# A change to a kernel

A Trainium2 kernel in Tile for eight cores. Each change is traced through the code before it is run; then its result is given, and at the end why.

## The inputs

From the reference program:

~~~python
D_MODEL = 1024
BATCH = 1
SEQ = 512
DEPTH = 2
HEAD_DIM = 64
MIX_WIDTH = D_MODEL
ATT_Q_HEADS = (MIX_WIDTH // 2) // HEAD_DIM
ATT_KV_HEADS = 2
ATT_GROUP = ATT_Q_HEADS // ATT_KV_HEADS
ATT_WIDTH = ATT_Q_HEADS * HEAD_DIM
ATT_KV_WIDTH = ATT_KV_HEADS * HEAD_DIM
WINDOW = 128
BLOCK = 128
RWKV_HEADS = (MIX_WIDTH // 4) // HEAD_DIM
RWKV_WIDTH = RWKV_HEADS * HEAD_DIM
DECAY_LORA = 64
ICLR_LORA = 64
GATE_LORA = 128
RWKV_GN_EPS = 64e-5
CONV_WIDTH = MIX_WIDTH - ATT_WIDTH - RWKV_WIDTH
CONV_K = 3
ATT_PROJ_WIDTH = ATT_WIDTH + 2 * ATT_KV_WIDTH
RWKV_SIZES = (RWKV_WIDTH, RWKV_WIDTH, RWKV_WIDTH, DECAY_LORA, ICLR_LORA, GATE_LORA)
RWKV_PROJ_WIDTH = 3 * RWKV_WIDTH + DECAY_LORA + ICLR_LORA + GATE_LORA
CONV_PROJ_WIDTH = 3 * CONV_WIDTH
PROJ_WIDTH = ATT_PROJ_WIDTH + RWKV_PROJ_WIDTH + CONV_PROJ_WIDTH
D_FF = 2816
N_MOD = 9
EPS = 1e-6
kernel_name = "hymba_style_hybrid_swa_rwkv7_shortconv_macaron_adaln"
_drawn_inputs = setup_float32
def setup_float32(seed: int = 0) -> dict:
    key = jax.random.key(0)
    ks = iter(jax.random.split(key, 32))
    nrm = lambda shape, s: jax.random.normal(next(ks), shape, jnp.float32) * s
    L, D = DEPTH, D_MODEL
    return {
        'x': nrm((BATCH, SEQ, D), 1.0),
        'c': nrm((BATCH, D), 1.0),
        'w_ada': nrm((L, D, N_MOD * D), 0.1 * D ** -0.5),
        'b_ada': nrm((L, N_MOD * D), 0.01),
        'g_ffn1': 1.0 + nrm((L, D), 0.05),
        'w_ffn1_in': nrm((L, D, 2 * D_FF), D ** -0.5),
        'w_ffn1_out': nrm((L, D_FF, D), D_FF ** -0.5),
        'g_mix': 1.0 + nrm((L, D), 0.05),
        'w_mix_in': nrm((L, D, PROJ_WIDTH), D ** -0.5),
        'w_mix_out': nrm((L, MIX_WIDTH, D), MIX_WIDTH ** -0.5),
        'att_q_gain': 1.0 + nrm((L, HEAD_DIM), 0.05),
        'att_k_gain': 1.0 + nrm((L, HEAD_DIM), 0.05),
        'att_sinks': nrm((L, ATT_Q_HEADS), 1.0),
        'rwkv_mu': jax.random.uniform(next(ks), (L, RWKV_PROJ_WIDTH), jnp.float32),
        'rwkv_w0': jax.random.uniform(next(ks), (L, RWKV_WIDTH), jnp.float32, -6.0, -1.0),
        'rwkv_w_w2': nrm((L, DECAY_LORA, RWKV_WIDTH), 0.1 * DECAY_LORA ** -0.5),
        'rwkv_a0': nrm((L, RWKV_WIDTH), 0.1),
        'rwkv_a_w2': nrm((L, ICLR_LORA, RWKV_WIDTH), 0.1 * ICLR_LORA ** -0.5),
        'rwkv_g_w2': nrm((L, GATE_LORA, RWKV_WIDTH), GATE_LORA ** -0.5),
        'rwkv_k_k': 1.0 + nrm((L, RWKV_WIDTH), 0.1),
        'rwkv_k_a': 1.0 + nrm((L, RWKV_WIDTH), 0.1),
        'rwkv_r_k': nrm((L, RWKV_HEADS, HEAD_DIM), 0.1),
        'rwkv_gn_w': 1.0 + nrm((L, RWKV_WIDTH), 0.05),
        'rwkv_gn_b': nrm((L, RWKV_WIDTH), 0.01),
        'conv_w': nrm((L, CONV_K, CONV_WIDTH), CONV_K ** -0.5),
        'g_ffn2': 1.0 + nrm((L, D), 0.05),
        'w_ffn2_in': nrm((L, D, 2 * D_FF), D ** -0.5),
        'w_ffn2_out': nrm((L, D_FF, D), D_FF ** -0.5),
    }
def setup_float32(seed=0):
    import zlib
    import numpy as np
    out = dict(_drawn_inputs(seed))
    spreads = {}
    factors = {'att_q_gain': 6.777,
     'att_k_gain': 7.327,
     'att_sinks': 12.419,
     'rwkv_w_w2': 8.0,
     'rwkv_a0': 3.526,
     'rwkv_a_w2': 3.645,
     'rwkv_gn_w': 3.338,
     'rwkv_gn_b': 8.0}
    for name, (base, spread) in spreads.items():
        noise = np.random.default_rng([zlib.crc32(name.encode()), seed]).standard_normal(out[name].shape)
        drawn = base * np.exp(spread * noise) if base else spread * noise
        out[name] = __import__('jax').numpy.asarray(drawn.astype(out[name].dtype))
    for name, factor in factors.items():
        out[name] = (out[name] * factor).astype(out[name].dtype)
    return out
def setup_inputs():
    return {k: jnp.asarray(v).astype(jnp.bfloat16) for k, v in setup_float32(0).items()}
~~~

## The kernel

This version passes the check below.

~~~python
from concourse import mybir
import concourse.bass as bass
from concourse.masks import make_identity
BF = mybir.dt.bfloat16
F32 = mybir.dt.float32
FH = mybir.dt.float16
I32 = mybir.dt.int32
ALU = mybir.AluOpType
AF = mybir.ActivationFunctionType
EPS = 1e-6
GN_EPS = 64e-5
NEG = -1e30
E05 = 0.6065306597126334
RSK, RS1, RS0 = 7.091169937227611, -3.334380736793054, 4.997306299611438
NP = 4
TOK = 512 // NP
OWN = TOK // 8
WB = 2
def input_shard_spec():
    return {}
def kernel(tc, ins, outs):
    nc = tc.nc
    V, S, T, Pl = nc.vector, nc.scalar, nc.tensor, nc.gpsimd
    r = nc.sync.partition_id()
    ra = nc.scalar.partition_id()
    head = r // 2
    kvh = r // 4
    oth = r + 1 - 2 * (r % 2)
    ds = bass.ds
    SYNC = mybir.DependencyInfo(mybir.DependencyClass.Sync, mybir.DependencyReason.DATA)
    hist = []
    small = []
    limit = [800000]
    def load(dst, src, nbytes, after=None):
        if not nbytes and after is None:
            nc.scalar.dma_start(dst, src)
            return
        i = nc.sync.dma_start(dst, src)
        for q in small[:2]:
            nc.sync.dma_start(*q)
        del small[:2]
        if after:
            tc.add_manual_dep(i.ins, after.ins.name, SYNC, reason="window")
        tot = 0
        for (j, b) in reversed(hist):
            tot += b
            if tot >= limit[0]:
                tc.add_manual_dep(i.ins, j.ins.name, SYNC, reason="pace")
                break
        hist.append((i, nbytes))
    import contextlib
    st = contextlib.ExitStack()
    with st, tc.block(name="body", schedule_with_timeline_sim=True):
        wp = st.enter_context(tc.sbuf_pool(name="wts", bufs=1))
        wp2 = st.enter_context(tc.sbuf_pool(name="wts2", bufs=2))
        cp = st.enter_context(tc.sbuf_pool(name="consts", bufs=1))
        wk = st.enter_context(tc.sbuf_pool(name="work", bufs=WB))
        ps2 = st.enter_context(tc.psum_pool(name="ps2", bufs=2))
        ps1 = st.enter_context(tc.psum_pool(name="ps1", bufs=1))
        def bank(tag, dt=F32, n=512):
            return (ps1 if tag in ("mm", "at") else ps2).tile([128, n], dt, name=tag)
        def wv(name, l):
            return ins[name][l].rearrange("(kt p) c -> p kt c", p=128)
        fin, fout, wmi, wmo = {}, {}, {}, {}
        def load_ffn_in(l, f, after=None):
            fin[l, f] = wp2.tile([128, 8, 704], BF, name="fin")
            wi = wv(f"w_ffn{f}_in", l)
            for k in range(2):
                for g in range(2):
                    load(fin[l, f][:, 4 * k:4 * k + 4, g * 352:(g + 1) * 352], wi[:, 4 * k:4 * k + 4, ds(r * 352 + g * 2816, 352)], 360448, after)
        def load_ffn_out(l, f, after=None):
            w = ins[f"w_ffn{f}_out"]
            fout[l, f] = wp2.tile([128, 3, 1024], BF, name="fout")
            for a in range(2):
                load(fout[l, f][:, a, :], w[l, ds(r * 352 + 128 * a, 128), :], 262144, after)
            Pl.memset(fout[l, f][0:32, 2, :], 0.0)
            load(fout[l, f][32:128, 2, :], w[l, ds(r * 352 + 256, 96), :], 196608, after)
        def load_mix(l, after=None):
            w = wmi[l] = wp.tile([128, 8, 736], BF, name=f"wmi{l}")
            s = wv("w_mix_in", l)
            def piece(dst, n, off):
                load(w[:, :, dst:dst + n], s[:, :, off if isinstance(off, slice) else ds(off, n)], 2048 * n * (2 if n < 256 else 1), after)
            piece(128, 64, head * 64 + 1024)
            piece(192, 64, head * 64 + 768)
            piece(256, 256, slice(1536, 1792))
            piece(512, 64, kvh * 64 + 640)
            piece(576, 32, r * 32 + 1280)
            piece(608, 32, oth * 32 + 1280)
            piece(0, 64, r * 64)
            piece(64, 64, kvh * 64 + 512)
            piece(640, 32, r * 32 + 1792)
            piece(672, 32, r * 32 + 2048)
            piece(704, 32, r * 32 + 2304)
            o = wmo[l] = wp.tile([128, 1024], BF, name=f"wmo{l}")
            load(o[0:64, :], ins["w_mix_out"][l, ds(r * 64, 64), :], 131072, after)
            load(o[64:96, :], ins["w_mix_out"][l, ds(r * 32 + 512, 32), :], 65536, after)
            load(o[96:128, :], ins["w_mix_out"][l, ds(r * 32 + 768, 32), :], 65536, after)
        vrow1 = cp.tile([128, 128], BF, name="vrow1")
        vrow2 = cp.tile([72, 128], BF, name="vrow2")
        vrow3 = cp.tile([32, 128], BF, name="vrow3")
        Pl.memset(vrow3[:], 0.0)
        kp = lambda ap: ap.rearrange("l (k p) -> (l k) p", p=128)
        warm = cp.tile([128, 1], F32, name="warm")
        V.memset(warm[:], 0.0)
        S.activation(warm[:], warm[:], AF.Tanh)
        crow = cp.tile([8, 128], BF, name="crow")
        nc.sync.dma_start(crow[:], kp(ins["c"][:, :]))
        wada = [wp.tile([128, 8, 1152], BF, name="wada")]
        for k in range(2):
            load(wada[0][:, 4 * k:4 * k + 4, 0:384], wv("w_ada", 0)[:, 4 * k:4 * k + 4, ds(r * 384, 384)], 393216)
        xo = wk.tile([128, 1024], BF, name="ho")
        for p in range(NP):
            load(xo[p * OWN:(p + 1) * OWN, :], ins["x"][0, ds(ra * OWN + p * TOK, OWN), :], 0)
        small.append((vrow1[0:8, :], kp(ins["c"][:, :])))
        small.append((vrow1[8:24, :], kp(ins["g_ffn1"][:, :])))
        small.append((vrow1[56:128, :], kp(ins["b_ada"][0:1, :])))
        small.append((vrow1[24:40, :], kp(ins["g_mix"][:, :])))
        small.append((vrow1[40:56, :], kp(ins["g_ffn2"][:, :])))
        mu = ins["rwkv_mu"]
        small.append((vrow3[0:2, 0:64], mu[:, ds(head * 64 + 256, 64)]))
        small.append((vrow3[0:2, 64:128], mu[:, ds(head * 64, 64)]))
        small.append((vrow3[2:4, :], mu[:, 768:896]))
        small.append((vrow3[4:6, :], mu[:, 896:1024]))
        small.append((vrow3[6:8, 64:96], mu[:, ds(r * 32 + 512, 32)]))
        small.append((vrow3[6:8, 96:128], mu[:, ds(oth * 32 + 512, 32)]))
        small.append((vrow3[8:10, 0:64], ins["rwkv_w0"][:, ds(head * 64, 64)]))
        small.append((vrow3[8:10, 64:128], ins["rwkv_a0"][:, ds(head * 64, 64)]))
        small.append((vrow3[10:12, 0:64], ins["rwkv_k_k"][:, ds(head * 64, 64)]))
        small.append((vrow3[12:14, 0:64], ins["rwkv_k_a"][:, ds(head * 64, 64)]))
        small.append((vrow3[14:16, 0:64], ins["rwkv_r_k"].rearrange("l h d -> l (h d)")[:, ds(head * 64, 64)]))
        small.append((vrow3[16:18, 0:32], ins["rwkv_gn_w"][:, ds(r * 32, 32)]))
        small.append((vrow3[18:20, 0:32], ins["rwkv_gn_b"][:, ds(r * 32, 32)]))
        small.append((vrow3[20:26, 0:32], ins["conv_w"].rearrange("l k c -> (l k) c")[:, ds(r * 32, 32)]))
        small.append((vrow3[26:28, 0:64], ins["att_q_gain"][:, :]))
        small.append((vrow3[28:30, 0:64], ins["att_k_gain"][:, :]))
        sinkb = cp.tile([128, 2], BF, name="sinkb")
        small.append((sinkb[:], ins["att_sinks"][:, ds(r, 1)].rearrange("l o -> o l").to_broadcast([128, 2])))
        w3 = cp.tile([128, 2, 128], BF, name="w3")
        V.memset(w3[:], 0.0)
        small.append((w3[0:64, :, 0:64], ins["rwkv_w_w2"].rearrange("l k c -> k l c")[:, :, ds(head * 64, 64)]))
        small.append((w3[64:128, :, 64:128], ins["rwkv_a_w2"].rearrange("l k c -> k l c")[:, :, ds(head * 64, 64)]))
        wg2 = cp.tile([128, 2, 32], BF, name="wg2")
        small.append((wg2[:], ins["rwkv_g_w2"].rearrange("l k c -> k l c")[:, :, ds(r * 32, 32)]))
        load_ffn_in(0, 1)
        load_ffn_out(0, 1)
        for k in range(4):
            load(wada[0][:, 2 * k:2 * k + 2, 384:1152], wv("w_ada", 0)[:, 2 * k:2 * k + 2, ds(r * 768 + 3072, 768)], 393216)
        load_mix(0)
        def load_later(after):
            load(vrow2[:], kp(ins["b_ada"][1:2, :]), 0, after)
            load_ffn_in(0, 2, after)
            load_ffn_out(0, 2, after)
            wada.append(wp.tile([128, 8, 1152], BF, name="wada"))
            for q in range(4):
                load(wada[1][:, 2 * q:2 * q + 2, :], wv("w_ada", 1)[:, 2 * q:2 * q + 2, ds(r * 1152, 1152)], 589824, after)
            load_ffn_in(1, 1, after)
            load_ffn_out(1, 1, after)
            load_mix(1, after)
        ident = cp.tile([128, 128], BF, name="ident")
        make_identity(nc, ident[:])
        identh = cp.tile([128, 128], FH, name="identh")
        V.tensor_copy(identh[:], ident[:])
        identf = cp.tile([128, 128], F32, name="identf")
        V.tensor_copy(identf[:], ident[:])
        nident = cp.tile([64, 64], BF, name="nident")
        V.tensor_scalar(nident[:], ident[0:64, 0:64], -1.0, None, op0=ALU.mult)
        onesD = cp.tile([128, 128], BF, name="onesD")
        V.memset(onesD[:], 1.0 / 1024.0)
        ones1 = cp.tile([128, 64], BF, name="ones1")
        V.memset(ones1[:], 1.0)
        onesf = cp.tile([128, 128], F32, name="onesf")
        V.memset(onesf[:], 1.0)
        blk2 = cp.tile([128, 2], BF, name="blk2")
        V.memset(blk2[:], 0.0)
        V.memset(blk2[0:64, 0:1], 1.0 / 64.0)
        V.memset(blk2[64:128, 1:2], 1.0 / 64.0)
        zcol = cp.tile([128, 4], F32, name="zcol")
        V.memset(zcol[:], 0.0)
        maskS = cp.tile([128, 256], BF, name="maskS")
        Pl.memset(maskS[:], 0.0)
        Pl.affine_select(out=maskS[:, 0:128], in_=maskS[:, 0:128], pattern=[[1, 128]], compare_op=ALU.is_gt,
                         fill=NEG, base=0, channel_multiplier=-1)
        Pl.affine_select(out=maskS[:, 128:256], in_=maskS[:, 128:256], pattern=[[-1, 128]], compare_op=ALU.is_ge,
                         fill=NEG, base=0, channel_multiplier=1)
        maskA = cp.tile([128, 256], F32, name="maskA")
        Pl.memset(maskA[:, 0:128], -1.0)
        Pl.memset(maskA[:, 128:256], 1.0)
        Pl.affine_select(out=maskA[:, 0:128], in_=maskA[:, 0:128], pattern=[[1, 128]], compare_op=ALU.is_gt,
                         fill=0.0, base=0, channel_multiplier=-1)
        Pl.affine_select(out=maskA[:, 128:256], in_=maskA[:, 128:256], pattern=[[1, 128]], compare_op=ALU.is_ge,
                         fill=0.0, base=0, channel_multiplier=-1)
        Pl.memset(maskA[0:64, 64:128], 0.0)
        Pl.memset(maskA[0:64, 192:256], 0.0)
        scm = cp.tile([64, 256], F32, name="scm")
        V.memset(scm[:], 1.0)
        for q in range(4):
            V.memset(scm[:, 64 * q:64 * q + 1], 0.0)
        bk2 = [cp.tile([128, 2, 2, 128], FH, name=f"bk2_{p}") for p in range(2)]
        for p in range(2):
            Pl.memset(bk2[p][:], 0.0)
        eps65 = cp.tile([64, 2, 4, 65], F32, name="eP65")
        V.memset(eps65[:], 1.0)
        mhalf = cp.tile([128, 1], F32, name="mhalf")
        V.memset(mhalf[:], -0.5)
        def rsqrt(x, shape, nm):
            sl = (slice(0, shape[0]),) + tuple(slice(0, s) for s in shape[1:])
            y = wk.tile([128] + shape[1:], F32, name=f"rsy_{nm}")[sl]
            t = wk.tile([128] + shape[1:], F32, name=f"rst_{nm}")[sl]
            if nm in ('g0', 'g1'):
                Pl.tensor_tensor(y, x, mhalf[sl[0]].to_broadcast(shape), op=ALU.pow)
                return y
            ti = wk.tile([128] + shape[1:], I32, name=f"rsi_{nm}")[sl]
            V.tensor_scalar(ti, x.bitcast(I32), 1, None, op0=ALU.arith_shift_right)
            V.tensor_scalar(y.bitcast(I32), ti, -1.0, 1597463007.0, op0=ALU.mult, op1=ALU.add)
            V.tensor_tensor(t, y, y, op=ALU.mult)
            V.tensor_tensor(t, t, x, op=ALU.mult)
            V.scalar_tensor_tensor(t, t, RS1, t, op0=ALU.add, op1=ALU.mult)
            V.scalar_tensor_tensor(y, t, RS0, y, op0=ALU.add, op1=ALU.mult)
            return y
        cT = cp.tile([128, 8], BF, name="cT")
        cth = cp.tile([128, 8], F32, name="cth")
        pcr = bank("at", BF, 1024)
        T.transpose(pcr[:, 0:8], crow[:], ident[0:8, 0:8])
        ccol = cp.tile([128, 8], F32, name="ccol")
        V.tensor_copy(ccol[:], pcr[:, 0:8])
        S.activation(cth[:], ccol[:], AF.Tanh, scale=0.5)
        V.scalar_tensor_tensor(cth[:], cth[:], 1.0, ccol[:], op0=ALU.add, op1=ALU.mult)
        V.tensor_scalar(cT[:], cth[:], 0.5, None, op0=ALU.mult)
        hres = [cp.tile([128, 8, OWN], F32, name=f"hres{p}") for p in range(NP)]
        px = bank("pj", BF, 1024)
        for kt in range(8):
            T.transpose(px[:, kt * 64:(kt + 1) * 64], xo[0:64, kt * 128:(kt + 1) * 128], ident[0:64, 0:64])
        xT = cp.tile([128, 8, 64], F32, name="xT")
        V.tensor_copy(xT[:].rearrange("p a b -> p (a b)"), px[:, 0:512])
        agb = [cp.tile([128, 8, 8, OWN], FH, name=f"agb{p}") for p in range(NP)]
        rsb = [cp.tile([128, 8, TOK], FH, name=f"rsb{p}") for p in range(NP)]
        snd = [cp.tile([128, 8, 8, OWN], FH, name=f"snd{p}") for p in range(NP)]
        hnb = [cp.tile([128, TOK], FH, name=f"hnb{p}") for p in range(NP)]
        mb = [cp.tile([128, 8, n], F32, name=f"mb{i}") for i, n in enumerate((3, 6, 9))]
        NS = 13 * NP + 3
        cc = st.enter_context(tc.collective(
            replica_groups=[list(range(8))],
            shared_outs=[t[:] for t in (*agb, *rsb, *mb)], sems=NS))
        sems = list(cc.sems)
        def gather(dst, src, pat="R p f -> S p R f"):
            s = sems.pop(0)
            n = cc.remote_dma_broadcast_einops(dst, src, remote_sem=s, repeat=pat)
            cc.wait_inc(s, n, acquire=[dst])
        def a2a(p):
            s = sems.pop(0)
            n = cc.remote_dma_broadcast_einops(rsb[p][:], snd[p][:].rearrange("p s a b -> p s (a b)"), remote_sem=s,
                                               rearrange="R p S f -> S p R f")
            cc.wait_inc(s, n, acquire=[rsb[p][:]])
        def ag(p):
            gather(agb[p][:].rearrange("p r a b -> p r (a b)"), hnb[p][:])
        def mod_part(l, c0, n, i):
            ps = bank("at")
            for j in range(n):
                for k in range(8):
                    T.matmul(ps[:, j:j + 1], wada[l][:, k, c0 + j * 128:c0 + (j + 1) * 128], cT[:, k:k + 1],
                             start=(k == 0), stop=(k == 7))
            ms = cp.tile([128, n], F32, name=f"ms{i}")
            V.tensor_copy(ms[:], ps[:, 0:n])
            gather(mb[i][:], ms[:])
        mods = {}
        def mod_cols(l, kind, m, sc, g):
            o = cp.tile([128, 8], F32, name=f"mod{l}_{m}")
            i, base = (2, 0) if l else ((0, 0) if m < 3 else (1, 24))
            src = mb[i][:].rearrange("p a b -> p (a b)")[:, m * 8 - base:m * 8 - base + 8]
            b = vT1[:, 56 + m * 8:64 + m * 8] if l == 0 else vT2[:, m * 8:m * 8 + 8]
            V.tensor_tensor(o[:], src, b, op=ALU.add)
            if kind == 1:
                V.scalar_tensor_tensor(o[:], o[:], 1.0, g, op0=ALU.add, op1=ALU.mult)
            if kind == 2:
                V.tensor_scalar(o[:], o[:], sc, sc, op0=ALU.mult, op1=ALU.add)
            mods[l, m] = o
        def mod_ready(l, ms):
            for m in ms:
                f = m // 3
                g = vT1[:, 8 + 16 * f + 8 * l:16 + 16 * f + 8 * l]
                mod_cols(l, m % 3, m, 1.0 if f == 1 else 0.25, g)
        def norm(p, l, f):
            G, Sh = mods[l, 3 * f + 1], mods[l, 3 * f]
            h = hres[p]
            sq = wk.tile([128, 8, OWN], BF, name="nsq")
            S.activation(sq[:], h[:], AF.Square)
            hg = wk.tile([128, 8, OWN], F32, name="nhg")
            V.tensor_tensor(hg[:], h[:], G[:].unsqueeze(2).to_broadcast([128, 8, OWN]), op=ALU.mult)
            ps = bank("mm")
            for kt in range(8):
                T.matmul(ps[:, 0:OWN], onesD[:], sq[:, kt, :], start=(kt == 0), stop=(kt == 7))
            x = wk.tile([128, OWN], F32, name="nx")
            V.tensor_scalar(x[:], ps[:, 0:OWN], EPS, RSK, op0=ALU.add, op1=ALU.mult)
            y = rsqrt(x[:], [128, OWN], "n")
            V.tensor_tensor(hg[:], hg[:], y.unsqueeze(1).to_broadcast([128, 8, OWN]), op=ALU.mult)
            V.tensor_tensor(hnb[p][:].rearrange("p (a b) -> p a b", b=OWN), hg[:],
                            Sh[:].unsqueeze(2).to_broadcast([128, 8, OWN]), op=ALU.add)
        def red(p, gate):
            ps = bank("mm")
            for R in range(8):
                T.matmul(ps[:, 0:TOK], ident[:], rsb[p][:, R, :], start=(R == 0), stop=(R == 7))
            t = wk.tile([128, 8, OWN], F32, name="redt")
            V.tensor_tensor(t[:], ps[:, 0:TOK].rearrange("p (a b) -> p a b", b=OWN),
                            gate[:].unsqueeze(2).to_broadcast([128, 8, OWN]), op=ALU.mult)
            V.tensor_tensor(hres[p][:], hres[p][:], t[:], op=ALU.add)
        def out_proj(p, mms, tag, split=False):
            for h in range(2):
                ps = bank(tag)
                for j in range(4):
                    kt = 4 * h + j
                    for i, (w, a) in enumerate(mms):
                        T.matmul(ps[:, j * TOK:(j + 1) * TOK], w[:, kt * 128:(kt + 1) * 128], a, start=(i == 0), stop=(i == len(mms) - 1))
                dst = snd[p][:, :, 4 * h:4 * h + 4, :].rearrange("p s k t -> p k s t")
                src = ps[:].rearrange("p (k s t) -> p k s t", s=8, t=OWN)
                if split and h:
                    V.tensor_copy(dst, src)
                else:
                    S.activation(dst, src, AF.Copy)
            a2a(p)
        def ffn(p, l, f, middle=None):
            wi, wo = fin[l, f], fout[l, f]
            tag = "rw1" if p % 2 and (f, p) != (2, 1) else "pj"
            pgu = [bank(tag), bank(tag)]
            for g in range(2):
                for m in range(3):
                    lo = g * 352 + (m * 128 if m < 2 else 224)
                    for kt in range(8):
                        last = T.matmul(pgu[g][:, m * TOK:(m + 1) * TOK].rearrange("p (s t) -> p s t", t=OWN),
                                        wi[:, kt, lo:lo + 128], agb[p][:, :, kt, :], start=(kt == 0), stop=(kt == 7))
            th = wk.tile([128, 3 * TOK], F32, name="fth")
            act = wk.tile([128, 3 * TOK], FH, name="fact")
            S.activation(th[:], pgu[0][:, 0:3 * TOK], AF.Tanh, scale=0.5)
            V.scalar_tensor_tensor(th[:], th[:], 1.0, pgu[0][:, 0:3 * TOK], op0=ALU.add, op1=ALU.mult)
            V.tensor_tensor(act[:], th[:], pgu[1][:, 0:3 * TOK], op=ALU.mult)
            if middle:
                middle(last)
            out_proj(p, [(wo[:, m, :], act[:, m * TOK:(m + 1) * TOK]) for m in range(3)], "rw0", split=(l == 1 and f == 2 and p == 3))
        carry, outs_mix, mixes, pins = {}, {}, {}, {}
        NOSYNC = mybir.DependencyInfo(mybir.DependencyClass.NoSync, mybir.DependencyReason.DATA)
        def mix(P, l, window=None):
            w = wmi[l]
            rw = f"rw{P}"
            c0 = 256 * P
            blk = lambda t, b: t[:, 128 * b:128 * b + 128]
            def proj(ps, p, lo, n):
                for kt in range(8):
                    o = T.matmul(ps[0:n].rearrange("p (s t) -> p s t", t=OWN), w[:, kt, lo:lo + n],
                                 agb[p][:, :, kt, :], start=(kt == 0), stop=(kt == 7))
                return o
            for b in range(2):
                pA = bank("pj")
                for i in (1, 0, 3, 2):
                    o = proj(pA[:, i * 128:(i + 1) * 128], 2 * P + b, (128, 256, 384, 512)[i], 128)
                S.activation(raw[:, :, 1 + c0 + 128 * b:129 + c0 + 128 * b], pA[:].rearrange("p (a t) -> p a t", t=128), AF.Copy)
            if window:
                window(o)
            m1 = bank("pj")
            m2 = bank("pj")
            for i, d in ((1, m1[:, 256:512]), (0, m1[:, 0:256]), (2, m2[:, 0:256])):
                T.matmul(d, dmu[:, l, i, 0, :], raw[:, i, 1 + c0:257 + c0], start=True, stop=False)
                T.matmul(d, dmu[:, l, i, 1, :], raw[:, i, c0:256 + c0], start=False, stop=True)
            for b in range(2):
                d, t0 = m2[:, 256 + 128 * b:384 + 128 * b], c0 + 128 * b
                T.matmul(d, raw[:, 3, 1 + t0:129 + t0], dmu[:, l, 3, 0, :], start=True, stop=False)
                T.matmul(d, raw[:, 3, t0:128 + t0], dmu[:, l, 3, 1, :], start=False, stop=True)
            P3 = wk.tile([128, 256], FH, name="P3")
            S.activation(P3[0:64, :], m1[0:64, 256:512], AF.Tanh)
            S.activation(P3[64:128, :], m1[64:128, 256:512], AF.Copy)
            kkc = vT3[0:64, 10 + l:11 + l]
            ps3 = bank(rw)
            T.matmul(ps3[:, 0:256], w3[:, l, :], P3[:], start=True, stop=True)
            th3 = wk.tile([128, 256], F32, name="th3")
            S.activation(th3[:], ps3[:, 0:256], AF.Tanh, scale=0.5, bias=hwa[:, l:l + 1])
            P2 = wk.tile([64, 2, 256], FH, name="P2")
            S.activation(P2[:, 0, :], m1[0:64, 0:256], AF.Copy)
            S.activation(P2[:, 1, :], m1[64:128, 0:256], AF.Copy)
            kr_, rr_ = P2[:, 0, :], P2[:, 1, :]
            sqk = wk.tile([64, 256], BF, name="sqk")
            S.activation(sqk[:], kr_, AF.Square, scale=kkc)
            for b in range(2):
                T.matmul(ps3[:, 256 + b:257 + b], blk(sqk, b), ones1[0:64, 0:1], start=True, stop=True)
            lw = wk.tile([64, 256], F32, name="lw")
            V.tensor_scalar(lw[:], th3[0:64, :], -0.5 * E05, -0.5 * E05, op0=ALU.mult, op1=ALU.add)
            cum = wk.tile([64, 256], F32, name="cum")
            V.tensor_tensor_scan(cum[:], scm[:], lw[:], 0.0, ALU.mult, ALU.add)
            ch = lambda t: t.rearrange("p (c t) -> p c t", t=64)
            eP = eps65[:, P]
            iP = wk.tile([64, 256], F32, name="iP")
            S.activation(iP[:], cum[:], AF.Exp, scale=-1.0)
            S.activation(eP[:, :, 1:65], ch(cum[:]), AF.Exp)
            ka = wk.tile([64, 2, 256], FH, name="ka")
            V.tensor_scalar(ka[:, 0, :], th3[64:128, :], hkk[:, l:l + 1], hkk[:, l:l + 1], op0=ALU.mult, op1=ALU.add)
            V.tensor_scalar(ka[:, 1, :], th3[64:128, :], hka[:, l:l + 1], oka[:, l:l + 1], op0=ALU.mult, op1=ALU.add)
            V.tensor_tensor(ka[:], ka[:], kr_.unsqueeze(1).to_broadcast([64, 2, 256]), op=ALU.mult)
            k2 = ka[:, 1, :]
            d2 = wk.tile([128, 2], F32, name="d2")
            V.tensor_scalar(d2[:], ps3[:, 256:258], 1e-24, None, op0=ALU.max)
            V.reciprocal(d2[:], d2[:])
            vtok = wk.tile([128, 2, 128], FH, name="vtok")
            S.activation(vtok[:].rearrange("p b c -> p (b c)"), m2[:, 256:512], AF.Copy)
            P4 = wk.tile([128, 256], FH, name="P4")
            S.activation(P4[:], m2[:, 0:256], AF.Tanh, scale=0.5)
            KR = wk.tile([64, 2, 256], BF, name="KR")
            BbKb = wk.tile([64, 2, 256], BF, name="BbKb")
            V.tensor_tensor(BbKb[:, 0, :], ka[:, 0, :], iP[:], op=ALU.mult)
            V.scalar_tensor_tensor(ch(KR[:, 0, :]), ch(kr_), kkc, eP[:, :, 0:64], op0=ALU.mult, op1=ALU.mult)
            V.tensor_tensor(BbKb[:, 1, :], ka[:, 1, :], iP[:], op=ALU.mult)
            psA = bank(rw)
            for a in range(2):
                for b in range(2):
                    T.matmul(psA[:, (2 * a + b) * 128:(2 * a + b + 1) * 128], blk(BbKb[:, a, :], b), blk(KR[:, 0, :], b),
                             start=True, stop=True)
            MS = wk.tile([128, 2, 2, 128], FH, name="MS")
            for b in range(2):
                V.scalar_tensor_tensor(MS[:, 0, b, :], psA[:, 128 * b:128 * b + 128], d2[:, b:b + 1], maskA[:, 0:128],
                                       op0=ALU.mult, op1=ALU.mult)
            V.tensor_tensor(MS[:, 1], psA[:, 256:512].rearrange("p (b c) -> p b c", c=128),
                            maskA[:, 0:128].unsqueeze(1).to_broadcast([128, 2, 128]), op=ALU.mult)
            V.tensor_tensor(ch(KR[:, 1, :]), ch(rr_), eP[:, :, 1:65], op=ALU.mult)
            rk = wk.tile([64, 256], FH, name="rk")
            Pl.tensor_tensor(rk[:], k2, rr_, op=ALU.mult)
            BK = wk.tile([64, 2, 4, 64], FH, name="BK")
            Pl.tensor_tensor(BK[:], BbKb[:].rearrange("p a (c t) -> p a c t", t=64),
                             eP[:, :, 64:65].unsqueeze(1).to_broadcast([64, 2, 4, 64]), op=ALU.mult)
            dP = wk.tile([64, 4, 64], F32, name="dP")
            pins[l, P] = Pl.tensor_tensor(dP[:], identf[0:64, 0:64].unsqueeze(1).to_broadcast([64, 4, 64]),
                             eP[:, :, 64:65].to_broadcast([64, 4, 64]), op=ALU.mult)
            pC = bank("pj")
            for b in range(2):
                proj(pC[:, 128 * b:128 * b + 128], 2 * P + b, 0, 128)
                o = proj(pC[:, 256 + 128 * b:384 + 128 * b], 2 * P + b, 640, 96)
            qk = wk.tile([128, 256], FH, name="qk")
            S.activation(qk[:], pC[:, 0:256], AF.Copy)
            csb = wk.tile([64, 256], FH, name="csb")
            S.activation(csb[:], pC[0:64, 256:512], AF.Copy)
            V.tensor_tensor(ubuf[:, 2 + c0:258 + c0], csb[32:64, :], pC[64:96, 256:512], op=ALU.mult)
            sqq = wk.tile([128, 256], BF, name="sqq")
            S.activation(sqq[:], qk[:], AF.Square)
            yall = wk.tile([128, 256], FH, name="yall")
            yield o
            kw = dict(skip_group_check=True)
            psm = bank("mm")
            T.matmul(psm[32:64, 256:512], dmu[:, l, 3, 0, 64:96], raw[:, 3, 1 + c0:257 + c0], start=True, stop=False, **kw)
            T.matmul(psm[32:64, 256:512], dmu[:, l, 3, 1, 64:96], raw[:, 3, c0:256 + c0], start=False, stop=True, **kw)
            for k in range(3):
                T.matmul(psm[0:32, 256:512], cwd[:, l, k, :], ubuf[:, c0 + k:c0 + k + 256], start=(k == 0), stop=(k == 2), **kw)
            T.matmul(psm[64:96, 0:256], wg2[:, l, :], P4[:], start=True, stop=True, **kw)
            T.matmul(psm[64:96, 256:512], rkm[:, l, :], rk[:], start=False, stop=True, **kw)
            gsb = wk.tile([32, 256], F32, name="gsb")
            S.activation(gsb[:], psm[64:96, 0:256], AF.Identity, scale=0.5, bias=hg2[:, l:l + 1])
            vf = wk.tile([32, 256], F32, name="vf")
            S.activation(vf[:], psm[32:64, 256:512], AF.Copy)
            bv = wk.tile([32, 256], F32, name="bv")
            V.tensor_tensor(bv[:], psm[64:96, 256:512], vf[:], op=ALU.mult)
            V.tensor_tensor(yall[96:128, :], psm[0:32, 256:512], csb[0:32, :], op=ALU.mult)
            yield o
            ptt = bank(rw, FH, 1024)
            for b in range(2):
                T.transpose(ptt[:, 128 * b:128 * b + 128], MS[:, 0, b, :], identh[:])
            N_ = wk.tile([128, 2, 128], FH, name="NN0")
            S.activation(N_[:].rearrange("p b c -> p (b c)"), ptt[:, 0:256], AF.Copy)
            X = bank(rw)
            for b in range(2):
                T.matmul(X[:, 128 * b:128 * b + 64], blk(KR[:, 0, :], b), nident[:], start=(b == 0), stop=True, skip_group_check=True)
                T.matmul(X[:, 128 * b + 64:128 * b + 128], MS[:, 1, b, :], vtok[:, b, 64:128], start=False, stop=True, skip_group_check=True)
            N0, N1 = [N_[:, b, :] for b in range(2)], [MS[:, 0, b, :] for b in range(2)]
            for j in range(6):
                if j < 5:
                    pN = bank(rw)
                    nn = wk.tile([128, 512], BF, name="NN")
                    for b in range(2):
                        T.matmul(pN[:, 256 + 128 * b:384 + 128 * b], N0[b], N1[b], start=True, stop=True)
                        if j < 4:
                            T.matmul(pN[:, 128 * b:128 * b + 128], N1[b], N0[b], start=True, stop=True)
                    lo_ = 0 if j < 4 else 256
                    S.activation(nn[:, lo_:512], pN[:, lo_:512], AF.Copy)
                xs = wk.tile([128, 256], BF, name="xs")
                V.tensor_copy(xs[:], X[:, 0:256])
                for b in range(2):
                    T.matmul(X[:, 128 * b:128 * b + 128], N1[b], blk(xs, b), start=False, stop=True, skip_group_check=True)
                N0, N1 = [blk(nn, b) for b in range(2)], [nn[:, 256 + 128 * b:384 + 128 * b] for b in range(2)]
            GH = wk.tile([128, 2, 128], FH, name="GH")
            for b in range(2):
                S.activation(GH[:, b, :], X[:, 128 * b:128 * b + 128], AF.Copy, scale=d2[:, b:b + 1])
            yield o
            pqk = bank("at")
            for b in range(2):
                T.matmul(pqk[:, 2 * b:2 * b + 2], blk(sqq, b), blk2[:], start=True, stop=True)
            stt = wk.tile([128, 4], F32, name="stt")
            V.tensor_scalar(stt[:], pqk[:, 0:4], EPS, RSK, op0=ALU.add, op1=ALU.mult)
            rs = rsqrt(stt[:], [128, 4], "s")
            rq8 = wk.tile([128, 4], F32, name="rq8")
            V.tensor_scalar(rq8[:], rs, 0.125, None, op0=ALU.mult)
            for b in range(2):
                dk = wk.tile([128, 128], FH, name="dk")
                V.tensor_scalar(dk[:], identh[:], rs[:, 2 * b + 1:2 * b + 2], None, op0=ALU.mult)
                T.matmul(pqk[64:128, 128 * b + 128:128 * b + 256], qkgB[:, l, :], dk[:], start=True, stop=True)
            kn = wk.tile([64, 256], FH, name="kn")
            V.tensor_tensor(kn[:], qk[64:128, :], pqk[64:128, 128:384], op=ALU.mult)
            psR = bank("at")
            for b in range(2):
                for a in range(2):
                    T.matmul(psR[:, (2 * a + b) * 128:(2 * a + b + 1) * 128], blk(BbKb[:, a, :], b), blk(KR[:, 1, :], b),
                             start=True, stop=True)
            MR = wk.tile([128, 2, 2, 128], FH, name="MR")
            V.tensor_tensor(MR[:].rearrange("p a b c -> p (a b) c"), psR[:].rearrange("p (a c) -> p a c", c=128),
                            maskA[:, 128:256].unsqueeze(1).to_broadcast([128, 4, 128]), op=ALU.mult)
            sc = bank("at")
            knp = [carry.get("kn"), kn[:, 0:128]]
            vtp = [carry.get("vtok"), vtok[:, 0, 0:64]]
            lo = [0 if P else 128, 0]
            for b in range(2):
                q, o_ = qk[0:64, 128 * b:128 * b + 128], 256 * b
                T.matmul(sc[:, o_ + lo[b]:o_ + 256], ident[:], maskS[:, lo[b]:256], start=True, stop=False)
                if lo[b] == 0:
                    T.matmul(sc[:, o_:o_ + 128], q, knp[b], start=False, stop=False)
                T.matmul(sc[:, o_ + 128:o_ + 256], q, kn[:, 128 * b:128 * b + 128], start=False, stop=True)
            nm = wk.tile([128, 2], F32, name="nm")
            if P:
                V.tensor_reduce(nm[:], sc[:].rearrange("p (b c) -> p b c", c=256), axis=mybir.AxisListType.X, op=ALU.max)
            else:
                for b in range(2):
                    V.tensor_reduce(nm[:, b:b + 1], sc[:, 256 * b + lo[b]:256 * b + 256], axis=mybir.AxisListType.X, op=ALU.max)
            V.tensor_tensor(nm[:], nm[:], rq8[:].rearrange("p (b j) -> p b j", j=2)[:, :, 0], op=ALU.mult)
            V.tensor_scalar(nm[:], nm[:], sinkf[:, l:l + 1], -1.0, op0=ALU.max, op1=ALU.mult)
            pr = wk.tile([128, 512], FH, name="pr")
            den = wk.tile([128, 2], F32, name="den")
            for b in range(2):
                sl = slice(256 * b + lo[b], 256 * b + 256)
                S.activation(pr[:, sl], sc[:, sl], AF.Exp, bias=nm[:, b:b + 1], scale=rq8[:, 2 * b:2 * b + 1], accum_out=den[:, b:b + 1])
            es = wk.tile([128, 2], F32, name="es")
            S.activation(es[:], nm[:], AF.Exp, bias=sinkf[:, l:l + 1])
            V.tensor_tensor(den[:], den[:], es[:], op=ALU.add)
            V.reciprocal(den[:], den[:])
            pTp = bank("at")
            for b in range(2):
                dn = wk.tile([128, 128], FH, name="dn")
                V.tensor_scalar(dn[:], identh[:], den[:, b:b + 1], None, op0=ALU.mult)
                for j in range(lo[b] // 128, 2):
                    c = 256 * b + 128 * j
                    T.matmul(pTp[:, c:c + 128], pr[:, c:c + 128], dn[:], start=True, stop=True)
            pT = wk.tile([128, 512], FH, name="pT")
            S.activation(pT[:, lo[0]:512], pTp[:, lo[0]:512], AF.Copy)
            psO = bank("at")
            kw = dict(skip_group_check=True)
            for b in range(2):
                o_ = psO[0:64, 128 * b:128 * b + 128]
                if lo[b] == 0:
                    T.matmul(o_, vtp[b], pT[:, 256 * b:256 * b + 128], start=True, stop=False)
                T.matmul(o_, vtok[:, b, 0:64], pT[:, 256 * b + 128:256 * b + 256], start=(lo[b] > 0), stop=True)
            S.activation(yall[0:64, :], psO[0:64, 0:256], AF.Copy)
            carry["kn"], carry["vtok"] = kn[:, 128:256], vtok[:, 1, 0:64]
            yield o
            pbk = bank(rw, FH, 1024)
            for b in range(2):
                for a in range(2):
                    T.transpose(pbk[:, 128 * b + 64 * a:128 * b + 64 * a + 64],
                                BK[:, a, 2 * b:2 * b + 2, :].rearrange("p c t -> p (c t)"), identh[0:64, 0:64])
            pbv = pbk[:, 0:256].rearrange("p (b k) -> p b k", k=128)
            S.activation(bk2[P][0:64, :, 0, :], pbv[0:64], AF.Copy)
            S.activation(bk2[P][64:128, :, 1, :], pbv[64:128], AF.Copy)
            yn = wk.tile([128, 2, 32], FH, name="yn")
            mv = wk.tile([128, 2, 2], F32, name="mv")
            xv = wk.tile([128, 2], F32, name="xv")
            Ys, ETs, Qps = [], [], []
            M = carry.get("M") if P else None
            for b in range(2):
                ps = bank(rw)
                Y, psE, psQ = ps[:, 0:64], ps[0:64, 64:192], ps[0:64, 192:320]
                psS = ps[0:64, 320:448]
                G_, H_ = GH[:, b, 0:64], GH[:, b, 64:128]
                vr, bk = vtok[:, b, 64:128], bk2[P][:, b]
                ncs = 1 if (P == 1 and b == 1) else 2
                T.matmul(Y, MR[:, 0, b, :], H_, start=True, stop=False, **kw)
                T.matmul(psE.rearrange("p (c k) -> p c k", k=64), G_, bk[:, :, 0:64], start=False, stop=True, **kw)
                T.matmul(psQ, G_, MR[:, 0, b, :], start=False, stop=True, **kw)
                for c in range(ncs):
                    o_ = psS[:, 64 * c:64 * c + 64]
                    T.matmul(o_, bk[:, c, 0:64], H_, start=False, stop=False, **kw)
                    T.matmul(o_, bk[:, c, 64:128], vr, start=False, stop=True, **kw)
                T.matmul(Y, MR[:, 1, b, :], vr, start=False, stop=True, **kw)
                ET = wk.tile([64, 2, 64], FH, name="ET")
                V.tensor_tensor(ET[:], psE.rearrange("p (c k) -> p c k", k=64), dP[:, 2 * b:2 * b + 2, :], op=ALU.add)
                Qp = wk.tile([64, 128], FH, name="Qp")
                V.tensor_tensor(Qp[:], psQ, blk(KR[:, 1, :], b), op=ALU.add)
                Ys.append((ps, psS, ncs))
                ETs.append(ET)
                Qps.append(Qp)
            for b in range(2):
                ps, psS, ncs = Ys[b]
                Ms = []
                for c in range(2):
                    Ms.append(M)
                    if c >= ncs:
                        break
                    o_ = psS[:, 64 * c:64 * c + 64]
                    if M is not None:
                        T.matmul(o_, ETs[b][:, c, :], M[:], start=False, stop=True, **kw)
                    M = wk.tile([64, 64], FH, name=f"M{2 * b + c}")
                    V.tensor_copy(M[:], o_)
                for c in range(2):
                    if Ms[c] is not None:
                        T.matmul(ps[64 * c:64 * c + 64, 0:64], Qps[b][:, 64 * c:64 * c + 64], Ms[c][:], start=False, stop=True, **kw)
                bst = wk.tile([128, 6], F32, name="bst")
                V.bn_stats(bst[:], ps[:, 0:64])
                V.bn_aggr(mv[:, b, :], bst[:])
            carry["M"] = M
            V.tensor_scalar(xv[:], mv[:, :, 1], GN_EPS, None, op0=ALU.add)
            rg = rsqrt(xv[:], [128, 2], f"g{P}")
            for b in range(2):
                V.tensor_scalar(yn[:, b, :], Ys[b][0][:, 0:32], mv[:, b, 0:1], rg[:, b:b + 1], op0=ALU.subtract, op1=ALU.mult)
            psT = bank(rw, FH, 1024)
            for b in range(2):
                T.transpose(psT[0:32, 128 * b:128 * b + 128], yn[:, b, :], identh[:])
            y1 = wk.tile([32, 256], F32, name="y1")
            V.scalar_tensor_tensor(y1[:], psT[0:32, 0:256], vT3[0:32, 16 + l:17 + l], bv[:], op0=ALU.mult, op1=ALU.add)
            V.scalar_tensor_tensor(yall[64:96, :], y1[:], vT3[0:32, 18 + l:19 + l], gsb[:], op0=ALU.add, op1=ALU.mult)
            for b in range(2):
                outs_mix[l, 2 * P + b] = (wmo[l][:], blk(yall, b))
            yield o
        mod_part(0, 0, 3, 0)
        sq0 = cp.tile([128, 8, 64], BF, name="sq0")
        S.activation(sq0[:].rearrange("p a b -> p (a b)"), px[:, 0:512], AF.Square)
        ps = bank("mm")
        for kt in range(8):
            T.matmul(ps[:, 0:64], onesD[:], sq0[:, kt, :], start=(kt == 0), stop=(kt == 7))
        x0 = cp.tile([128, 64], F32, name="x0")
        V.tensor_scalar(x0[:], ps[:, 0:64], EPS, RSK, op0=ALU.add, op1=ALU.mult)
        y0 = rsqrt(x0[:], [128, 64], "0")
        vT1 = cp.tile([128, 128], F32, name="vT1")
        pt = bank("at", BF, 1024)
        T.transpose(pt[:, 0:128], vrow1[:], ident[:])
        V.tensor_copy(vT1[:], pt[:, 0:128])
        mod_ready(0, (0, 1, 2))
        G0, S0 = mods[0, 1], mods[0, 0]
        hg0 = cp.tile([128, 8, 64], F32, name="hg0")
        V.tensor_tensor(hg0[:], xT[:], G0[:].unsqueeze(2).to_broadcast([128, 8, 64]), op=ALU.mult)
        for p in range(NP):
            sl = slice(p * OWN, (p + 1) * OWN)
            V.tensor_tensor(hg0[:, :, sl], hg0[:, :, sl], y0[:, sl].unsqueeze(1).to_broadcast([128, 8, OWN]), op=ALU.mult)
            V.tensor_tensor(hnb[p][:].rearrange("p (a b) -> p a b", b=OWN), hg0[:, :, sl],
                            S0[:].unsqueeze(2).to_broadcast([128, 8, OWN]), op=ALU.add)
            ag(p)
        for p in range(NP):
            Pl.tensor_copy(hres[p][:], xT[:, :, p * OWN:(p + 1) * OWN])
        vT3 = cp.tile([128, 32], F32, name="vT3")
        omu = cp.tile([128, 8], F32, name="omu")
        hwa = cp.tile([128, 2], F32, name="hwa")
        hka = cp.tile([64, 2], F32, name="hka")
        hkk = cp.tile([64, 2], F32, name="hkk")
        oka = cp.tile([64, 2], F32, name="oka")
        qkg = cp.tile([64, 2], F32, name="qkg")
        rkm = cp.tile([64, 2, 32], FH, name="rkm")
        sinkf = cp.tile([128, 2], F32, name="sinkf")
        def small_consts():
            pt3 = bank("at", BF, 1024)
            T.transpose(pt3[:, 0:32], vrow3[:], ident[0:32, 0:32])
            V.tensor_copy(vT3[:], pt3[:, 0:32])
            V.tensor_scalar(omu[:], vT3[:, 0:8], -1.0, 1.0, op0=ALU.mult, op1=ALU.add)
            V.tensor_scalar(hwa[:], vT3[:, 8:10], 0.5, None, op0=ALU.mult)
            V.tensor_scalar(hkk[:], vT3[0:64, 10:12], 0.5, None, op0=ALU.mult)
            V.tensor_scalar(hka[:], vT3[0:64, 12:14], 0.5, None, op0=ALU.mult)
            V.tensor_scalar(oka[:], vT3[0:64, 12:14], -0.5, 1.0, op0=ALU.mult, op1=ALU.add)
            V.tensor_tensor(qkg[:], vT3[0:64, 26:28], vT3[0:64, 28:30], op=ALU.mult)
            V.tensor_tensor(rkm[:], onesf[0:64, 0:64].rearrange("p (l c) -> p l c", c=32), vT3[0:64, 14:16].unsqueeze(2).to_broadcast([64, 2, 32]), op=ALU.mult)
            tc.keep_in_program_order(V.tensor_copy(sinkf[:], sinkb[:]))
        dmu = cp.tile([128, 2, 4, 2, 128], FH, name="dmu")
        cwd = cp.tile([32, 2, 3, 32], FH, name="cwd")
        qkgB = cp.tile([128, 2, 64], FH, name="qkgB")
        hg2 = cp.tile([32, 2], F32, name="hg2")
        raw = cp.tile([128, 4, 513], FH, name="raw")
        Pl.memset(raw[:, :, 0:1], 0.0)
        ubuf = cp.tile([32, 514], FH, name="ubuf")
        Pl.memset(ubuf[:, 0:2], 0.0)
        def mix_consts(l):
            for i in range(4):
                S.activation(dmu[:, l, i, 0, :], identh[:], AF.Copy, scale=omu[:, 2 * i + l:2 * i + l + 1])
                S.activation(dmu[:, l, i, 1, :], identh[:], AF.Copy, scale=vT3[:, 2 * i + l:2 * i + l + 1])
            for k in range(3):
                V.tensor_scalar(cwd[:, l, k, :], identh[0:32, 0:32], vT3[0:32, 20 + 3 * l + k:21 + 3 * l + k], None, op0=ALU.mult)
            dq = cp.tile([64, 64], F32, name=f"dq{l}")
            V.tensor_scalar(dq[:], identf[0:64, 0:64], qkg[:, l:l + 1], None, op0=ALU.mult)
            pk = bank("at")
            T.matmul(pk[:, 0:64], onesf[0:64, :], dq[:], start=True, stop=True)
            T.matmul(pk[0:32, 64:65], wg2[:, l, :], ones1[:, 0:1], start=True, stop=True)
            V.tensor_copy(qkgB[:, l, :], pk[:, 0:64])
            V.tensor_scalar(hg2[:, l:l + 1], pk[0:32, 64:65], 0.5, None, op0=ALU.mult)
        vT2 = cp.tile([128, 72], F32, name="vT2")
        stages = []
        for l in range(2):
            for f in range(3):
                stages.append((l, f))
        def reduce_next(i, p):
            l, f = stages[i]
            red(p, mods[l, 3 * f + 2])
            if i < 5:
                norm(p, *stages[i + 1])
                return
            V.tensor_copy(hnb[p][:].bitcast(BF), hres[p][:].rearrange("p a b -> p (a b)"))
        def gather_next(i, p):
            if i < 5:
                ag(p)
                return
            hb, ab = hnb[p][:].bitcast(BF), agb[p][:].bitcast(BF)
            gather(ab, hb.rearrange("p (k t) -> p k t", t=OWN), "R p k t -> S p k R t")
        def finish(p):
            ab = agb[p][:].bitcast(BF)
            po = bank(f"rw{p % 2}", BF, 1024)
            for kt in range(8):
                T.transpose(po[:, kt * 128:(kt + 1) * 128], ab[:, kt, :, :].rearrange("p r t -> p (r t)"), ident[:])
            ho = wk.tile([128, 1024], BF, name="ho")
            V.tensor_copy(ho[:, 0:512], po[:, 0:512])
            S.activation(ho[:, 512:1024], po[:, 512:1024], AF.Copy)
            nc.sync.dma_start(outs[0][0, p * TOK:(p + 1) * TOK, :], ho[:])
        def rest_of_mods(last):
            with tc.issue_after(last.ins):
                mod_part(0, 384, 6, 1)
                mod_ready(0, range(3, 9))
        def mix_setup(last):
            with tc.issue_after(last.ins):
                small_consts()
                mix_consts(0)
        def both(last):
            rest_of_mods(last)
            mix_setup(last)
        def mods1(last):
            with tc.issue_after(last.ins):
                pt2 = bank("at", BF, 1024)
                T.transpose(pt2[:, 0:72], vrow2[:], ident[0:72, 0:72])
                V.tensor_copy(vT2[:], pt2[:, 0:72])
                mod_part(1, 0, 9, 2)
                mod_ready(1, range(9))
        def window1(o):
            load_ffn_in(1, 2, o)
            load_ffn_out(1, 2, o)
        middle = {(0, 1): both, (2, 0): lambda o: mix_consts(1)}
        prog = "C00 C01 R00 C02 R01 C03 R02 R03 C10 D10 D10 D10 D10 O10 O11 M00 C12 D12 D12 D12 D12 R10 R11 O12 O13 R12 R13  C20 C21 R20 C22 R21 C23 R22 C30 R23 C31 R30 C32 R31 C33 R32 R33 C40 D40 D40 D40 D40 C42 O40 O41 D42 D42 R40 R41 D42 D42 O42 O43 R42 R43  C50 C51 R50 C52 R51 C53 R52 F50 F51 R53 F52 F53"
        for ev in prog.split():
            i, p = int(ev[1]), int(ev[2])
            l, f = stages[i]
            if ev[0] == "O":
                out_proj(p, [outs_mix[l, p]], f"rw{p // 2}")
                if p == 0 and (l, 1) in pins:
                    tc.add_manual_dep(cc.last_trigger.ins, pins[l, 1].ins.name, NOSYNC, reason="queue")
            elif ev[0] == "F":
                finish(p)
            elif ev[0] in "RN":
                with tc.high_priority() if f != 1 else contextlib.nullcontext():
                    reduce_next(i, p)
                if ev[0] == "R":
                    gather_next(i, p)
            elif ev[0] == "G":
                gather_next(i, p)
            elif ev[0] == "D":
                next(mixes[i, p])
            elif ev[0] == "M":
                mods1(o)
            elif f == 1:
                steps = mix(p // 2, l, None if p else (load_later, window1)[l])
                o = next(steps)
                mixes[i, p] = steps
            else:
                ffn(p, l, 1 if f == 0 else 2, middle.get((i, p)))
~~~

## The check

Each version is built for the chip and then run in the instruction-level simulator with its race detector on. The run must end, and the outputs must be finite and agree with the reference within bounds. A version can fail by a data race, a semaphore race, a deadlock, NaN or inf, wrong values, a read of memory that it has not written, or a refusal by the build. The simulator fills memory that was never written with NaN and refuses most reads of bytes that still belong to an earlier tile. Tile gives a tile its slot at its first write; tiles of one tag take their slots in the order in which the code first writes them, while other ready work may be reordered; a deadlock over slots is found when the kernel is built.

## Change 1, to the kernel above

~~~diff
--- before.py
+++ after.py
@@ -105,12 +105,13 @@
         S.activation(warm[:], warm[:], AF.Tanh)
         crow = cp.tile([8, 128], BF, name="crow")
         nc.sync.dma_start(crow[:], kp(ins["c"][:, :]))
+        xo = wk.tile([128, 1024], BF, name="ho")
+        for p in range(NP):
+            e, c = (nc.sync, r) if p < 2 else (nc.scalar, ra)
+            e.dma_start(xo[p * OWN:(p + 1) * OWN, :], ins["x"][0, ds(c * OWN + p * TOK, OWN), :])
         wada = [wp.tile([128, 8, 1152], BF, name="wada")]
         for k in range(2):
             load(wada[0][:, 4 * k:4 * k + 4, 0:384], wv("w_ada", 0)[:, 4 * k:4 * k + 4, ds(r * 384, 384)], 393216)
-        xo = wk.tile([128, 1024], BF, name="ho")
-        for p in range(NP):
-            load(xo[p * OWN:(p + 1) * OWN, :], ins["x"][0, ds(ra * OWN + p * TOK, OWN), :], 0)
         small.append((vrow1[0:8, :], kp(ins["c"][:, :])))
         small.append((vrow1[8:24, :], kp(ins["g_ffn1"][:, :])))
         small.append((vrow1[56:128, :], kp(ins["b_ada"][0:1, :])))
~~~

### Trace

1. The diff has one hunk, in two parts.
   - Added before the `wada` tile: `xo = wk.tile([128, 1024], BF, name="ho")` and four DMAs of `ins["x"]` rows into `xo`. For p = 0, 1 they go on `nc.sync` with index `r`; for p = 2, 3 on `nc.scalar` with `ra`.
   - Removed after the `wada` loads: the same tile and four `load(..., 0)` calls, which all went to `nc.scalar` with `ra`.
   - Touched: pool `wk`, tag `ho`, the sync and scalar DMA queues, and the place of these DMAs relative to `load`, `hist` and `small`.

2. Shapes and indices. OWN = 512/4/8 = 16 and TOK = 128. Trip p=0 writes `xo[0:16, :]` from rows `r*16 .. r*16+15`. Trip p=1 writes `xo[16:32]` from `r*16+128`, p=2 writes `xo[32:48]` from `ra*16+256`, and p=3 writes `xo[48:64]` from `ra*16+384`. For r = 7 the last row is 112+384+15 = 511, which is inside 512. The four destinations are disjoint and cover 0:64. The reader is `T.transpose(px[...], xo[0:64, kt * 128:(kt + 1) * 128], ident[0:64, 0:64])`, so every byte it reads has been written. Source and destination are both BF, so no cast occurs, and both queues may carry a plain copy.

3. Do `r` and `ra` belong to the engines that now use them? `r = nc.sync.partition_id()` is used with `nc.sync`, and `ra = nc.scalar.partition_id()` with `nc.scalar`. The conditional `(nc.sync, r) if p < 2 else (nc.scalar, ra)` pairs them correctly. Other sync loads already use expressions of r, such as `ds(r * 384, 384)`; `c * OWN + p * TOK` has the same form. Both ids hold the same core number, so the rows agree with the old ones. This closes.

4. Does leaving out `load` lose a side effect? In the old code, nbytes = 0 and `after` None met `if not nbytes and after is None:`, which issued on scalar and returned. Nothing was appended to `hist` and no `small` entry was drained. The new direct calls also touch neither. The pacing sum over `hist` therefore sees the same sequence: wada 393216 twice, then fin pieces. The `small` list is filled after the wada loads in both versions, so the two wada loads drain nothing either way, and `for q in small[:2]` first runs in `load_ffn_in(0, 1)`.

5. Do all `small` entries still go out? The number of later loads is unchanged: 4 for fin, 3 for fout, 4 for wada, and 14 for load_mix, making 25 calls and 50 places. The entries are 5 up to `g_ffn2`, then 16 for vrow3 and one each for sinkb, two w3 and wg2, about 25. All are drained, as before.

6. Slot order of tag `ho`. Pool `wk` has bufs = WB = 2. The first tile named `ho` is still `xo`, first written by DMA; the next are the four `ho` tiles in `finish`. No other `ho` tile lies between the old and the new place, so the order of first writes is xo, F50, F51, F52, F53. The third one takes xo's slot after the eight transposes, whose output feeds `xT` long before. No cycle arises here.

7. Could two queues writing one tile race? The regions are disjoint partition ranges, so order between them is immaterial. The Trainium skill's DMA page says completion is not FIFO per issuing engine and that only the full semaphore count means landed; the transposes therefore need waits on both queues' DMAs. Those waits are generated from tracked accesses to `xo`, as it is a pool tile and no critical section surrounds the reads. Only partitions 0:64 are read, so the unwritten 64:128 never appear.

8. Neighbours on the queues. On sync, `crow`'s load is followed by two x loads and then the wada pieces. None waits on another engine, and pace edges join later loads to earlier ones only. On scalar, `S.activation(warm...)` precedes two DMAs where four stood; the warm Tanh depends only on `V.memset(warm[:], 0.0)`. No instruction waits backwards, so no deadlock forms. Collective semaphores (`NS = 13 * NP + 3`) are untouched.

9. Names: `e` and `c` are new kernel locals. Does `c` shadow anything? Later uses are inside `mix`, where `c` is bound by its own loops and `c = 256 * b + 128 * j`; `ins["c"]` is a string key. `p` was already a loop name there. No module-level or outer `e` is read. Space is unchanged: the same tile in the same tag.

10. Nothing was found that alters values, order or memory. The riskiest new access is the sync-queue write of `xo[0:32]`, read by the transposes beside the scalar-queue half; it closes by the disjoint slices `xo[p * OWN:(p + 1) * OWN, :]` and the tracked read `xo[0:64, ...]`. The forecast is a pass, with the load only moved and split over two queues.

Verdict before the run: it passes the check (chance of passing: 96 in 100).

### Result

The version passed the check.

## Why change 1 passed

A near version read memory that it had not written, or went out of bounds:

~~~text
concourse.bass_interp.WorkerFailure: Worker process crashed during simulation: 1 (exit code 1), 2 (exit code 1), 3 (exit code 1), 4 (exit code 1), 5 (exit code 1), 6 (exit code 1), 7 (exit code 1), 8 (exit code 1)
Worker 1 raised ValueError: ho_129: access pattern [[16384, 4], [1, 16384]] at element offset 0, with 2-byte elements, spans bytes [0, 32768) of each partition, counted from the tensor's first byte there, but the tensor's bytes there are [0, 2048). On trn2 a run past the end does not wrap into the next partition: it lands on whatever is allocated after the tensor in the same one. Keep the access inside the tensor, or allocate one tensor that covers the whole range
[cut]
~~~

From that version to this one:

~~~diff
--- before.py
+++ after.py
@@ -106,9 +106,11 @@
         crow = cp.tile([8, 128], BF, name="crow")
         nc.sync.dma_start(crow[:], kp(ins["c"][:, :]))
+        xo = wk.tile([128, 1024], BF, name="ho")
+        for p in range(NP):
+            e, c = (nc.sync, r) if p < 2 else (nc.scalar, ra)
+            e.dma_start(xo[p * OWN:(p + 1) * OWN, :], ins["x"][0, ds(c * OWN + p * TOK, OWN), :])
         wada = [wp.tile([128, 8, 1152], BF, name="wada")]
         for k in range(2):
             load(wada[0][:, 4 * k:4 * k + 4, 0:384], wv("w_ada", 0)[:, 4 * k:4 * k + 4, ds(r * 384, 384)], 393216)
-        xo = wk.tile([128, 1024], BF, name="ho")
-        load(xo[0:64, :].rearrange("(p t) d -> p t d", p=NP), ins["x"][0].rearrange("(p q) d -> p q d", p=NP)[:, ds(ra * OWN, OWN), :], 0)
         small.append((vrow1[0:8, :], kp(ins["c"][:, :])))
         small.append((vrow1[8:24, :], kp(ins["g_ffn1"][:, :])))
~~~

The easiest place to break was the SBUF side of the x load. In this version each DMA writes `xo[p * OWN:(p + 1) * OWN, :]`: 16 partitions in the leading dim, then 1024 elements along each row. With 2-byte elements that is 2048 bytes, exactly the tile's row, and the four slices cover 0:64, which is all that `xo[0:64, kt * 128:(kt + 1) * 128]` reads.

The near version aimed one DMA at the same 64 partitions through `xo[0:64, :].rearrange("(p t) d -> p t d", p=NP)`. There `t` steps whole partitions in a dim that is not the leading one. The message shows it: `[[16384, 4], [1, 16384]]`, where 16 × 1024 = 16384 elements make one run of 32768 bytes against 2048 in a partition. The rule comes from the message, and the Trainium skill's DMA page agrees: the partition comes from dim 0 only, and later steps stay inside that partition's row.

Moving two of the pieces to `nc.sync` adds nothing unordered. `(nc.sync, r)` and `(nc.scalar, ra)` keep each id with its own engine, the destinations are disjoint, and Tile's tracked accesses to `xo` make the transposes wait for both queues.

On a chip. No chip run of this version is shown, and a pass in the simulator leaves that open.

The trace in hindsight. Step 2 decided it: the four slices are plain partition ranges, fill 0:64, and the source rows end at 112+384+15 = 511. Step 3 (ids with their engines) and step 7 (both queues waited for) closed the other real risks. Recounted: 25 later loads give 50 places for 25 small entries, and the first `ho` tile is `xo` in both orders. The run settles the doubts about slot order, the two queues and the new names. Step 2 did not name the dim-0 rule on which the near version failed; its per-`p` slices satisfy it. Step 7 rests on Tile's dependency tracking, which lies outside the printed kernel.

To carry over. When an SBUF tile's load is merged, split or moved between DMA queues, check that each SBUF-side pattern steps partitions only in its leading dim and keeps its later dims inside one row.
